# A change to a kernel

A Trainium2 kernel in raw Bass. Each change is traced through the code before it is run; then its result is given, and at the end why.

## The inputs

From the reference program:

~~~python
D_MODEL = 1024
BATCH = 1
SEQ = 1024
DEPTH = 2
HEAD_DIM = 64
A_HEADS = D_MODEL // 4 // HEAD_DIM
A_WIDTH = A_HEADS * HEAD_DIM
B_HEADS = D_MODEL // 2 // (2 * HEAD_DIM)
B_QK = B_HEADS * 2 * HEAD_DIM
B_V = B_HEADS * 2 * HEAD_DIM
C_WIDTH = D_MODEL // 4
MIX_WIDTH = A_WIDTH + B_V + C_WIDTH
IN_COLS = 3 * A_WIDTH + 2 * B_QK + B_V + 3 * C_WIDTH
SPLITS = (A_WIDTH, 2 * A_WIDTH, 3 * A_WIDTH,
          3 * A_WIDTH + B_QK, 3 * A_WIDTH + 2 * B_QK, 3 * A_WIDTH + 2 * B_QK + B_V,
          3 * A_WIDTH + 2 * B_QK + B_V + C_WIDTH, 3 * A_WIDTH + 2 * B_QK + B_V + 2 * C_WIDTH)
DILATED_PATTERNS = ((128, 1), (512, 4), (2048, 16))
Q_BLOCK = 128
CONV_WIDTH = 3
D_FF = ((8 * D_MODEL // 3 + 127) // 128) * 128
ROPE_THETA = 500000.0
ROPE_FRACTION = 4
NORM_EPS = 1e-6
SUBLN_EPS = 1e-5
kernel_name = "hybrid_dilated_diffattn_shortconv_block"
_drawn_inputs = setup_inputs
def setup_inputs(seed: int = 0) -> dict:
    key = jax.random.key(seed)
    ks = jax.random.split(key, 16)
    def nrm(k, shape, scale):
        return jax.random.normal(k, shape, jnp.float32) * scale
    return {
        "x": nrm(ks[0], (BATCH, SEQ, D_MODEL), 1.0),
        "positions": jnp.tile(jnp.arange(SEQ, dtype=jnp.int32)[None, :], (BATCH, 1)),
        "norm_mix_g": 1.0 + nrm(ks[1], (DEPTH, D_MODEL), 0.05),
        "w_in": nrm(ks[2], (DEPTH, D_MODEL, IN_COLS), D_MODEL ** -0.5),
        "lambda_q1": nrm(ks[3], (DEPTH, HEAD_DIM), 0.1),
        "lambda_k1": nrm(ks[4], (DEPTH, HEAD_DIM), 0.1),
        "lambda_q2": nrm(ks[5], (DEPTH, HEAD_DIM), 0.1),
        "lambda_k2": nrm(ks[6], (DEPTH, HEAD_DIM), 0.1),
        "subln_g": 1.0 + nrm(ks[7], (DEPTH, 2 * HEAD_DIM), 0.05),
        "conv_mix_w": nrm(ks[8], (DEPTH, CONV_WIDTH, C_WIDTH), CONV_WIDTH ** -0.5),
        "w_out": nrm(ks[9], (DEPTH, MIX_WIDTH, D_MODEL), MIX_WIDTH ** -0.5),
        "norm_ffn_g": 1.0 + nrm(ks[10], (DEPTH, D_MODEL), 0.05),
        "w_up": nrm(ks[11], (DEPTH, D_MODEL, 2 * D_FF), D_MODEL ** -0.5),
        "conv_ffn_w": nrm(ks[12], (DEPTH, CONV_WIDTH, D_FF), CONV_WIDTH ** -0.5),
        "w_down": nrm(ks[13], (DEPTH, D_FF, D_MODEL), D_FF ** -0.5),
        "final_g": 1.0 + nrm(ks[14], (D_MODEL,), 0.05),
    }
def setup_inputs(seed=0):
    import zlib
    import numpy as np
    out = dict(_drawn_inputs(seed))
    spreads = {}
    factors = {}
    for name, (base, spread) in spreads.items():
        noise = np.random.default_rng([zlib.crc32(name.encode()), seed]).standard_normal(out[name].shape)
        drawn = base * np.exp(spread * noise) if base else spread * noise
        out[name] = __import__('jax').numpy.asarray(drawn.astype(out[name].dtype))
    for name, factor in factors.items():
        out[name] = (out[name] * factor).astype(out[name].dtype)
    return out
~~~

## The kernel

This version passes the check below. Parts that the changes do not touch are left out, as marked.

~~~python
import math
from contextlib import ExitStack
import numpy as np
import concourse.bass as bass
import concourse.mybir as mybir
P = 128
D_MODEL = 1024
SEQ = 1024
DEPTH = 2
HEAD_DIM = 64
A_UNITS = D_MODEL // 4 // P
B_UNITS = D_MODEL // 2 // P
C_UNITS = D_MODEL // 4 // P
D_FF = ((8 * D_MODEL // 3 + 127) // 128) * 128
F_TILES = D_FF // P
KT = D_MODEL // P
QB = SEQ // P
HALF = 512
TAPS = 3
DILATED = ((128, 1), (512, 4), (2048, 16))
ROPE_DIMS = HEAD_DIM // 4
ROPE_THETA = 500000.0
ROPE_PAIRS = ROPE_DIMS // 2
CHUNKS = P // ROPE_PAIRS
CHUNK = SEQ // CHUNKS
NORM_EPS, SUBLN_EPS = 1e-6, 1e-5
SCALE = HEAD_DIM ** -0.5
NEG = -1e30
MIX_UNITS = A_UNITS + B_UNITS + C_UNITS
LAYER_TILES = 4 * MIX_UNITS + 3 * F_TILES
TILES = DEPTH * LAYER_TILES
W_SLOTS = 2
SQUARES_BEHIND = 3
DOWN_PAIRS = 3
FILLED = 4
V_FFN_G, V_NEXT_G = 0, KT
V_CONV_MIX = 2 * KT
V_CONV_FFN = V_CONV_MIX + TAPS * C_UNITS
V_SUBLN = V_CONV_FFN + TAPS * F_TILES
V_LAMBDA = V_SUBLN + 1
V_LAM_INIT = V_LAMBDA + 4
V_ONE_LESS = V_LAM_INIT + 1
V_NEG_LAM = V_ONE_LESS + 1
V_SUBLN_SCALED = V_NEG_LAM + 1
NV = V_SUBLN_SCALED + 1
TWO_PI = 2 * math.pi
TURN_A = 6.28125
TURN_B = float(np.float32(int((TWO_PI - TURN_A) * 2 ** 20) / 2 ** 20))
TURN_C = TWO_PI - TURN_A - TURN_B
ROUNDER = 1.5 * 2 ** 23
SIN_END = 3.1415925
class Seen:
    def __init__(self):
        self.count = {}
    def __call__(self, semaphore, n=1):
        self.count[semaphore] = self.count.get(semaphore, 0) + n
        return self.count[semaphore]
    def settle(self, engine):
        for semaphore, n in self.count.items():
            if n:
                engine.wait_ge(semaphore, n).then_inc(semaphore, -n)
                self.count[semaphore] = 0
def build(nc, x_t, positions, stream, vectors, first_g, frequency, identity, masks, out_t):
    f32, f32r, bf16, i32 = (mybir.dt.float32, mybir.dt.float32r, mybir.dt.bfloat16, mybir.dt.int32)
    ALU, ACT = mybir.AluOpType, mybir.ActivationFunctionType
    ctx = ExitStack()
    with ctx:
        def sbuf(name, shape, dtype=f32):
            return ctx.enter_context(nc.sbuf_tensor(name, shape, dtype))
        def sem(name):
            return ctx.enter_context(nc.semaphore(name))
        h = sbuf("h", [P, KT, SEQ])
        x_hi = sbuf("x_hi", [P, KT, SEQ], f32r)
        x_lo = sbuf("x_lo", [P, KT, SEQ], f32r)
        stage = sbuf("stage", [P, W_SLOTS, D_MODEL])
        w_hi = sbuf("w_hi", [P, W_SLOTS, D_MODEL], f32r)
        w_lo = sbuf("w_lo", [P, W_SLOTS, D_MODEL], f32r)
        mix_hi = sbuf("mix_hi", [P, SEQ], f32r)
        mix_lo = sbuf("mix_lo", [P, SEQ], f32r)
        q_cur, k_cur = sbuf("q_cur", [P, SEQ]), sbuf("k_cur", [P, SEQ])
        v_cur = sbuf("v_cur", [P, QB, P])
        q_next, k_next = sbuf("q_next", [P, SEQ]), sbuf("k_next", [P, SEQ])
        v_next = sbuf("v_next", [P, SEQ])
        shuffled = sbuf("shuffled", [P, SEQ])
        prob = sbuf("prob", [P, 2, 2, SEQ])
# ... lines 86 to 90 left out
        cos_t, sin_t = sbuf("cos_t", [P, SEQ]), sbuf("sin_t", [P, SEQ])
        eye, ones = sbuf("eye", [P, P]), sbuf("ones", [P, P])
        mask = sbuf("mask", [P, 3, SEQ], bf16)
        vec = sbuf("vec", [P, DEPTH, NV])
        lay = sbuf("lay", [P, NV])
        gain = sbuf("gain", [P, KT])
        freq = sbuf("freq", [P, 1])
        taps = sbuf("taps", [P, 2 * TAPS])
        lam = sbuf("lam", [P, 2 * DEPTH])
        lam_exp = sbuf("lam_exp", [P, 2 * DEPTH])
        neg_top = sbuf("neg_top", [P, 2, 2])
        total, share = sbuf("total", [P, 2, 2]), sbuf("share", [P, 2, 2])
        head_sums = sbuf("head_sums", [P, QB])
        rs = sbuf("rs", [P, 4, QB])
        ps = ctx.enter_context(nc.psum_tensor("ps", [P, 8, HALF], f32))
        squares = (q_cur[:, :], k_cur[:, :], prob[:, 0, 1, :], prob[:, 1, 1, :])
        diagonal = prob[:, 0, 0, :]
        heads_flat = heads[:, :, :].rearrange("p b d -> p (b d)")
        place, angle, turns, minus_sin, plus_sin, cosine = (
            heads_flat[:, n * CHUNK:(n + 1) * CHUNK] for n in range(6))
        def bank(b, n=1):
            return ps[:, b:b + n, :].rearrange("p b t -> p (b t)")
        PROJ, SCORE, TURNED, HEAD = 0, 2, 6, 7
        DOWN = SCORE
        SPARE = SCORE + 2
        stage_full = [sem(f"stage_full{s}") for s in range(W_SLOTS)]
        stage_free = sem("stage_free")
        w_ready, w_free = sem("w_ready"), sem("w_free")
        pool_seq = sem("pool_seq")
        vectors_in, gain_in = sem("vectors_in"), sem("gain_in")
        eye_in, masks_in = sem("eye_in"), sem("masks_in")
        pos_in, tables_in = sem("pos_in"), sem("tables_in")
        x_in = [sem(f"x_in{m}") for m in range(KT)]
        lam_ready = sem("lam_ready")
        dve_seq, act_seq = sem("dve_seq"), sem("act_seq")
        x_lo_ready = sem("x_lo_ready")
        half_done, half_free = sem("half_done"), sem("half_free")
        down_done, down_free = sem("down_done"), sem("down_free")
        mix_ready = sem("mix_ready")
        h_new = sem("h_new")
        x_hi_ready, x_hi_kept = sem("x_hi_ready"), sem("x_hi_kept")
        squares_ready, squares_used = sem("squares_ready"), sem("squares_used")
        sum_done = sem("sum_done")
        diag_ready = sem("diag_ready")
        spread_done = sem("spread_done")
        rstd_ready = sem("rstd_ready")
        cur_ready = sem("cur_ready")
        next_ready, next_free = sem("next_ready"), sem("next_free")
# ... lines 139 to 151 left out
        angle_ready, tables_free = sem("angle_ready"), sem("tables_free")
        lam_summed = sem("lam_summed")
        lam_exped = sem("lam_exped")
# ... lines 155 to 157 left out
        def _(sp):
            seen = Seen()
            sp.dma_start(vec[:, :, :].rearrange("p l v -> p (l v)"), vectors).then_inc(vectors_in, 16)
            rounds = stream.rearrange("(r s) p n -> r s p n", s=W_SLOTS)
            with sp.Fori(0, TILES // W_SLOTS) as r:
                for s in range(W_SLOTS):
                    sp.wait_ge(stage_free, seen(stage_free))
                    sp.dma_start(stage[:, s, :], rounds[bass.ds(r, 1), s, :, :].rearrange("o p n -> (o p) n"))\
                      .then_inc(stage_full[s], 16)
                seen.settle(sp)
            for m in range(KT):
                sp.wait_ge(out_ready, m + 1)
                sp.dma_start(out_t[m * P:(m + 1) * P, :], h[:, m, :]).then_inc(out_done, 16)
            sp.wait_ge(out_done, 16 * KT)
        @block.gpsimd
        def _(pool):
            seen = Seen()
            pool.sem_inc(stage_free, W_SLOTS)
            with pool.Fori(0, TILES // W_SLOTS):
                for s in range(W_SLOTS):
                    pool.wait_ge(stage_full[s], seen(stage_full[s], 16))
                    pool.wait_ge(w_free, seen(w_free))
                    pool.tensor_copy(w_hi[:, s, :], stage[:, s, :]).then_inc(pool_seq, 1)
                    pool.wait_ge(pool_seq, seen(pool_seq))
                    pool.tensor_tensor(w_lo[:, s, :], stage[:, s, :], w_hi[:, s, :].bitcast(f32), ALU.subtract)\
                        .then_inc(pool_seq, 1)
                    pool.wait_ge(pool_seq, seen(pool_seq))
                    pool.sem_inc(w_ready, 1)
                    pool.sem_inc(stage_free, 1)
                seen.settle(pool)
        @block.tensor
        def _(pe):
            seen = Seen()
            slot = [0]
            def next_slot():
                s = slot[0]
                slot[0] = (s + 1) % W_SLOTS
                return s
            def three_pass(out, slices, moving, start, stop):
                (s, w), (hi, lo) = slices, moving
                first = pe.matmul(out, w_hi[:, s, w], hi, start=start, stop=False)
                pe.matmul(out, w_hi[:, s, w], lo, start=False, stop=False)
                return first, pe.matmul(out, w_lo[:, s, w], hi, start=False, stop=stop)
            def project_half(s, n):
                t = slice(n * HALF, (n + 1) * HALF)
                if n == 0:
                    pe.wait_ge(w_ready, seen(w_ready))
                pe.wait_ge(half_free, seen(half_free))
                for k in range(KT):
                    begun, last = three_pass(bank(PROJ + n), (s, slice(k * P, (k + 1) * P)),
                                             (x_hi[:, k, t], x_lo[:, k, t]), k == 0, k == KT - 1)
                    if n == 0 and k == 0:
                        begun.then_inc(w_free, 1)
                last.then_inc(half_done, 1)
            def project():
                s = next_slot()
                for n in range(2):
                    project_half(s, n)
            def down(last=False):
                pairs = 2 if last else DOWN_PAIRS
                s = next_slot()
                pe.wait_ge(w_ready, seen(w_ready))
                pe.wait_ge(mix_ready, seen(mix_ready))
                if last:
                    pe.wait_ge(down_free, seen(down_free))
                for m in range(KT):
                    pe.wait_ge(down_free, seen(down_free))
                    for n in range(2):
                        t = slice(n * HALF, (n + 1) * HALF)
                        begun, ended = three_pass(bank(DOWN + 2 * (m % pairs) + n), (s, slice(m * P, (m + 1) * P)),
                                                  (mix_hi[:, t], mix_lo[:, t]), True, True)
                        if m == 0 and n == 0:
                            begun.then_inc(w_free, 1)
                    ended.then_inc(down_done, 1)
                    if last and m >= SQUARES_BEHIND:
                        sum_squares(m - SQUARES_BEHIND)
                if last:
                    pe.sem_inc(down_free, 1)
            def sum_squares(m):
                pe.wait_ge(squares_ready, seen(squares_ready))
                for b in range(QB):
                    last = pe.matmul(ps[:, HEAD, b:b + 1], squares[m % 4][:, b * P:(b + 1) * P], ones[:, 0:1],
                                     start=m == 0 and b == 0, stop=m == KT - 1, skip_group_check=True)
                if m == KT - 1:
                    last.then_inc(sum_done, 1)
                elif m < KT - 4:
                    last.then_inc(squares_used, 1)
            def spread():
                pe.wait_ge(diag_ready, seen(diag_ready))
                for n in range(2):
                    last = pe.matmul(bank(SCORE + n), ones[:, :], diagonal[:, n * HALF:(n + 1) * HALF],
                                     start=True, stop=True)
                last.then_inc(spread_done, 1)
            def start_normed():
                slots = (next_slot(), next_slot())
                banks = (PROJ, SPARE)
                pe.wait_ge(half_free, seen(half_free, 2))
                for s, first_bank in zip(slots, banks):
                    pe.wait_ge(w_ready, seen(w_ready))
                    for k in range(KT):
                        w = slice(k * P, (k + 1) * P)
                        if s == slots[0]:
                            pe.wait_ge(x_hi_ready, seen(x_hi_ready))
                        for n in range(2):
                            t = slice(n * HALF, (n + 1) * HALF)
                            begun = pe.matmul(bank(first_bank + n), w_hi[:, s, w], x_hi[:, k, t],
                                              start=k == 0, stop=False)
                            if s == slots[0] and k == 0 and n == 0:
                                begun.then_inc(w_free, 1)
                            pe.matmul(bank(first_bank + n), w_lo[:, s, w], x_hi[:, k, t], start=False, stop=False)
                        if s == slots[0] and 1 <= k <= SQUARES_BEHIND:
                            sum_squares(KT - SQUARES_BEHIND + k - 1)
                for s, first_bank in zip(slots, banks):
                    for k in range(KT):
                        w = slice(k * P, (k + 1) * P)
                        if s == slots[0]:
                            pe.wait_ge(x_lo_ready, seen(x_lo_ready))
                        for n in range(2):
                            last = pe.matmul(bank(first_bank + n), w_hi[:, s, w], x_lo[:, k, n * HALF:(n + 1) * HALF],
                                             start=False, stop=k == KT - 1)
                            if k == KT - 1:
                                last.then_inc(half_done, 1)
                            elif s == slots[1] and k == 0 and n == 0:
                                last.then_inc(w_free, 1)
                    if s == slots[0]:
                        spread()
            def scores(i, j):
# ... lines 285 to 289 left out
                for n in range(0, keys, HALF):
                    wide = min(HALF, keys - n)
                    last = pe.matmul(ps[:, SCORE + 2 * j + n // HALF, 0:wide], q_cur[rows, i * P:(i + 1) * P],
                                     k_cur[rows, n:n + wide], start=True, stop=True)
                last.then_inc(score_done, 1)
            def turn(source, blocks):
                for b in range(blocks):
                    last = pe.transpose(ps[:, TURNED, b * P:(b + 1) * P], source[:, b * P:(b + 1) * P], eye[:, :])
                last.then_inc(turned_done, 1)
            def groups(i, dilated):
                return [(j, b, min(4, i + 1 - b)) for j in ((1, 0) if dilated else (0,)) for b in range(0, i + 1, 4)]
            def start_attend(i, dilated):
                j, b, blocks = groups(i, dilated)[0]
                pe.wait_ge(prob_ready, seen(prob_ready))
                turn(prob[:, i % 2, j, b * P:], blocks)
# ... lines 305 to 319 left out
            def turn_v():
                pe.wait_ge(v_ready, seen(v_ready))
                for b in range(QB):
                    last = pe.transpose(ps[:, TURNED + b // 4, (b % 4) * P:(b % 4 + 1) * P],
                                        v_next[:, b * P:(b + 1) * P], eye[:, :])
                last.then_inc(v_turned, 1)
            def turn_heads():
                pe.wait_ge(heads_ready, seen(heads_ready))
                for b in range(QB):
                    last = pe.transpose(ps[:, SCORE + b // 4, (b % 4) * P:(b % 4 + 1) * P], heads[:, b, :], eye[:, :])
                last.then_inc(heads_turned, 1)
            def unit(dilated):
                for i in range(QB):
# ... lines 333 to 348 left out
                project_half(s, 0)
                turn_heads()
                project_half(s, 1)
                down()
            pe.wait_ge(lam_ready, seen(lam_ready))
            pe.matmul(ps[:, TURNED, 0:2 * DEPTH], ones[:, :], lam[:, :], start=True, stop=True).then_inc(lam_summed, 1)
            for m in range(KT - SQUARES_BEHIND):
                sum_squares(m)
            pe.wait_ge(eye_in, 16)
            seen.settle(pe)
            with pe.Fori(0, DEPTH):
                start_normed()
                project()
                seen.settle(pe)
# ... lines 363 to 380 left out
                        project()
                        project()
                        down()
                    seen.settle(pe)
                down(last=True)
                seen.settle(pe)
            for m in range(KT - SQUARES_BEHIND, KT):
                sum_squares(m)
            spread()
        @block.scalar
        def _(act):
            seen = Seen()
            def square_tile(m, loaded):
                if loaded:
                    act.wait_ge(x_in[m], 16)
                else:
                    act.wait_ge(h_new, seen(h_new))
                if m >= 4:
                    act.wait_ge(squares_used, seen(squares_used))
                act.activation(squares[m % 4], h[:, m, :], ACT.Square).then_inc(squares_ready, 1)
            def head_tile(m):
                act.activation(x_hi[:, m, :], h[:, m, :], ACT.Copy, scale=gain[:, m:m + 1]).then_inc(act_seq, 1)
                act.wait_ge(act_seq, seen(act_seq))
                act.sem_inc(x_hi_ready, 1)
                act.sem_inc(x_hi_kept, 1)
            def prepare(loaded=False):
                for m in range(KT):
                    square_tile(m, loaded)
                    if SQUARES_BEHIND + 1 <= m < KT - 1:
                        head_tile(m - SQUARES_BEHIND - 1)
                for m in range(KT - SQUARES_BEHIND - 2, KT):
                    head_tile(m)
            def keep_rstd():
                act.wait_ge(spread_done, seen(spread_done))
                act.activation(rstd_all[:, :], bank(SCORE, 2), ACT.Copy).then_inc(rstd_ready, 1)
            def keep_turned(out):
                act.wait_ge(turned_done, seen(turned_done))
                act.activation(out, ps[:, TURNED, 0:out.shape[-1]], ACT.Copy).then_inc(turned_out, 1)
            def keep_v():
                act.wait_ge(v_turned, seen(v_turned))
                act.activation(v_cur[:, :, :].rearrange("p b d -> p (b d)"), bank(TURNED, 2), ACT.Copy)\
                   .then_inc(v_kept, 1)
            def keep_next():
                for new, cur in ((q_next, q_cur), (k_next, k_cur)):
                    act.wait_ge(next_ready, seen(next_ready))
                    act.activation(cur[:, :], new[:, :], ACT.Copy).then_inc(act_seq, 1)
                    act.wait_ge(act_seq, seen(act_seq))
                act.sem_inc(cur_ready, 1)
                act.sem_inc(next_free, 1)
            def keep_head(i, dilated):
                act.wait_ge(head_done, seen(head_done))
                if dilated:
                    for j in range(2):
                        dims = slice(HEAD_DIM * j, HEAD_DIM * (j + 1))
                        act.activation(heads[:, i, dims], ps[:, HEAD, dims], ACT.Copy, scale=share[:, i % 2, j:j + 1])\
                           .then_inc(act_seq, 1)
                        act.wait_ge(act_seq, seen(act_seq))
                else:
                    act.activation(heads[:, i, :], ps[:, HEAD, 0:P], ACT.Copy).then_inc(act_seq, 1)
                    act.wait_ge(act_seq, seen(act_seq))
                    act.activation(square[:, :], ps[:, HEAD, 0:P], ACT.Square, accum_out=head_sums[:, i:i + 1])\
                       .then_inc(act_seq, 1)
                    act.wait_ge(act_seq, seen(act_seq))
                act.sem_inc(head_free, 1)
            def exps(i, j, dilated):
                scores = prob[:, i % 2, j, 0:(i + 1) * P]
                more = {} if dilated else {"accum_out": total[:, i % 2, j:j + 1]}
                act.wait_ge(top_ready, seen(top_ready))
                act.activation(scores, scores, ACT.Exp, bias=neg_top[:, i % 2, j:j + 1], scale=-1.0, **more)\
                   .then_inc(exp_done, 1)
            def keep_hi(source):
                act.wait_ge(value_ready, seen(value_ready))
                act.activation(mix_hi[:, :], source, ACT.Copy).then_inc(hi_ready, 1)
            def unit(dilated, next_attends=True):
                keep_v()
                exps(0, 1, dilated)
# ... lines 457 to 472 left out
            def conv_center(out, tap):
                act.wait_ge(gate_ready, seen(gate_ready))
                act.activation(out, padded[:, TAPS - 1:], ACT.Copy, scale=tap).then_inc(gate_used, 1)
            def hidden(f):
                conv_center(k_next[:, :], taps[:, TAPS * (f % 2) + 2:TAPS * (f % 2) + 3])
                act.wait_ge(conv_ready, seen(conv_ready))
                act.activation(k_next[:, :], k_next[:, :], ACT.Silu).then_inc(silu_done, 1)
                keep_hi(k_next[:, :])
            act.sem_inc(head_free, 1)
            act.dma_start(place.bitcast(i32), positions).then_inc(pos_in, 16)
            act.dma_start(freq[:, :], frequency).then_inc(pos_in, 16)
            act.dma_start(gain[:, :], first_g).then_inc(gain_in, 16)
            for m in range(KT):
                act.dma_start(h[:, m, :], x_t[m * P:(m + 1) * P, :]).then_inc(x_in[m], 16)
            act.dma_start(eye[:, :], identity).then_inc(eye_in, 16)
            act.dma_start(mask[:, :, :].rearrange("p m t -> p (m t)"), masks).then_inc(masks_in, 16)
            act.wait_ge(angle_ready, seen(angle_ready))
            for wave, out in ((turns, minus_sin), (angle, plus_sin), (place, cosine)):
                act.activation(out, wave, ACT.Sin).then_inc(act_seq, 1)
            act.wait_ge(act_seq, seen(act_seq, 3))
            act.wait_ge(tables_free, 1)
            for head in (0, HEAD_DIM):
                for row, table, source in ((head, sin_t, minus_sin), (head + ROPE_PAIRS, sin_t, plus_sin),
                                           (head, cos_t, cosine), (head + ROPE_PAIRS, cos_t, cosine)):
                    act.dma_start(table[row:row + ROPE_PAIRS, :], source).then_inc(tables_in, 16)
            act.wait_ge(gain_in, 16)
            prepare(loaded=True)
            act.wait_ge(lam_summed, seen(lam_summed))
            act.activation(lam_exp[:, :], ps[:, TURNED, 0:2 * DEPTH], ACT.Exp).then_inc(lam_exped, 1)
            seen.settle(act)
            with act.Fori(0, DEPTH):
                keep_rstd()
                keep_next()
                seen.settle(act)
                with act.Fori(0, A_UNITS):
# ... lines 508 to 529 left out
        def _(dve):
            seen = Seen()
            def evacuate(n, out, first_bank=PROJ):
                t = slice(n * HALF, (n + 1) * HALF)
                dve.wait_ge(half_done, seen(half_done))
                dve.tensor_tensor(out[:, t], bank(first_bank + n), rstd_all[:, t], ALU.mult).then_inc(dve_seq, 1)
                dve.wait_ge(dve_seq, seen(dve_seq))
                if first_bank == PROJ:
                    dve.sem_inc(half_free, 1)
            def absorb():
                for m in range(KT):
                    dve.wait_ge(x_hi_kept, seen(x_hi_kept))
                    dve.scalar_tensor_tensor(x_lo[:, m, :], h[:, m, :], gain[:, m:m + 1], x_hi[:, m, :].bitcast(f32),
                                             ALU.mult, ALU.subtract).then_inc(dve_seq, 1)
                    dve.wait_ge(dve_seq, seen(dve_seq))
                    dve.sem_inc(x_lo_ready, 1)
            def add_down(m, pairs=DOWN_PAIRS):
                dve.wait_ge(down_done, seen(down_done))
                dve.tensor_tensor(h[:, m, :], bank(DOWN + 2 * (m % pairs), 2), h[:, m, :], ALU.add)\
                   .then_inc(dve_seq, 1)
                dve.wait_ge(dve_seq, seen(dve_seq))
                dve.sem_inc(down_free, 1)
            def add_last_down(g):
                dve.tensor_copy(gain[:, :], lay[:, g:g + KT]).then_inc(dve_seq, 1)
                dve.wait_ge(dve_seq, seen(dve_seq))
                for m in range(KT):
                    add_down(m, 2)
                    dve.sem_inc(h_new, 1)
# ... lines 558 to 575 left out
            def start_norm():
                dve.wait_ge(sum_done, seen(sum_done))
                y = rsqrt(ps[:, HEAD, 0:QB], D_MODEL, NORM_EPS)
                for b in range(QB):
                    dve.tensor_scalar(diagonal[:, b * P:(b + 1) * P], eye[:, :], y[:, b:b + 1], None, ALU.mult)\
                       .then_inc(dve_seq, 1)
                dve.wait_ge(dve_seq, seen(dve_seq, QB))
                dve.sem_inc(diag_ready, 1)
                dve.wait_ge(rstd_ready, seen(rstd_ready))
            def rotate(x):
                swap = [p ^ (ROPE_DIMS // 2) for p in range(32)]
                dve.stream_shuffle(shuffled[:, :], x[:, :], swap).then_inc(dve_seq, 1)
                dve.wait_ge(dve_seq, seen(dve_seq))
                dve.tensor_tensor(shuffled[:, :], shuffled[:, :], sin_t[:, :], ALU.mult).then_inc(dve_seq, 1)
                dve.wait_ge(dve_seq, seen(dve_seq))
                dve.tensor_tensor(x[:, :], x[:, :], cos_t[:, :], ALU.mult).then_inc(dve_seq, 1)
                dve.wait_ge(dve_seq, seen(dve_seq))
                dve.tensor_tensor(x[:, :], x[:, :], shuffled[:, :], ALU.add).then_inc(dve_seq, 1)
                dve.wait_ge(dve_seq, seen(dve_seq))
                dve.sem_inc(next_ready, 1)
# ... lines 596 to 636 left out
            def keep_lo(source, gain=1.0):
                dve.wait_ge(hi_ready, seen(hi_ready))
                dve.scalar_tensor_tensor(mix_lo[:, :], source, gain, mix_hi[:, :].bitcast(f32),
                                         ALU.mult, ALU.subtract).then_inc(dve_seq, 1)
                dve.wait_ge(dve_seq, seen(dve_seq))
                dve.sem_inc(mix_ready, 1)
# ... lines 643 to 675 left out
            def conv_taps(out, tap):
                dve.wait_ge(gate_used, seen(gate_used))
                for back in (1, 2):
                    dve.scalar_tensor_tensor(out[:, :], padded[:, TAPS - 1 - back:TAPS - 1 - back + SEQ],
                                             tap(TAPS - 1 - back), out[:, :], ALU.mult, ALU.add).then_inc(dve_seq, 1)
                    dve.wait_ge(dve_seq, seen(dve_seq))
            def hidden(f, down=True, up_bank=PROJ):
                for n in range(2):
                    evacuate(n, padded[:, TAPS - 1:])
# ... lines 685 to 692 left out
                dve.wait_ge(silu_done, seen(silu_done))
                dve.tensor_tensor(k_next[:, :], k_next[:, :], q_next[:, :], ALU.mult).then_inc(dve_seq, 1)
                dve.wait_ge(dve_seq, seen(dve_seq))
                dve.sem_inc(value_ready, 1)
                keep_lo(k_next[:, :])
            dve.memset(ones[:, :], 1.0).then_inc(dve_seq, 1)
            dve.wait_ge(dve_seq, seen(dve_seq))
            dve.memset(padded[:, 0:TAPS - 1], 0.0).then_inc(dve_seq, 1)
            dve.wait_ge(dve_seq, seen(dve_seq))
            dve.sem_inc(half_free, 2)
            dve.sem_inc(down_free, DOWN_PAIRS)
            dve.sem_inc(w_free, 1)
            dve.wait_ge(vectors_in, 16)
            for layer in range(DEPTH):
                for n in range(2):
                    c = V_LAMBDA + 2 * n
                    dve.tensor_tensor(lam[:, 2 * layer + n:2 * layer + n + 1], vec[:, layer, c:c + 1],
                                      vec[:, layer, c + 1:c + 2], ALU.mult).then_inc(dve_seq, 1)
                    dve.wait_ge(dve_seq, seen(dve_seq))
            dve.sem_inc(lam_ready, 1)
            dve.wait_ge(pos_in, 32)
            dve.tensor_copy(angle, place.bitcast(i32)).then_inc(dve_seq, 1)
            dve.wait_ge(dve_seq, seen(dve_seq))
            dve.tensor_scalar(angle, angle, freq[:, 0:1], None, ALU.mult).then_inc(dve_seq, 1)
            dve.wait_ge(dve_seq, seen(dve_seq))
            dve.tensor_scalar(turns, angle, 1 / TWO_PI, None, ALU.mult).then_inc(dve_seq, 1)
            dve.wait_ge(dve_seq, seen(dve_seq))
            dve.tensor_scalar(turns, turns, ROUNDER, None, ALU.add).then_inc(dve_seq, 1)
            dve.wait_ge(dve_seq, seen(dve_seq))
            dve.tensor_scalar(turns, turns, -ROUNDER, None, ALU.add).then_inc(dve_seq, 1)
            dve.wait_ge(dve_seq, seen(dve_seq))
            for part in (TURN_A, TURN_B, TURN_C):
                dve.scalar_tensor_tensor(angle, turns, -part, angle, ALU.mult, ALU.add).then_inc(dve_seq, 1)
                dve.wait_ge(dve_seq, seen(dve_seq))
            dve.tensor_scalar(angle, angle, -SIN_END, SIN_END, ALU.max, ALU.min).then_inc(dve_seq, 1)
            dve.wait_ge(dve_seq, seen(dve_seq))
            dve.tensor_scalar(turns, angle, -1.0, None, ALU.mult).then_inc(dve_seq, 1)
            dve.wait_ge(dve_seq, seen(dve_seq))
            dve.tensor_tensor(place, turns, angle, ALU.min).then_inc(dve_seq, 1)
            dve.wait_ge(dve_seq, seen(dve_seq))
            dve.tensor_scalar(place, place, math.pi / 2, None, ALU.add).then_inc(dve_seq, 1)
            dve.wait_ge(dve_seq, seen(dve_seq))
            dve.sem_inc(angle_ready, 1)
            dve.memset(sin_t[:, :], 0.0).then_inc(dve_seq, 1)
            dve.wait_ge(dve_seq, seen(dve_seq))
            dve.memset(cos_t[:, :], 1.0).then_inc(dve_seq, 1)
            dve.wait_ge(dve_seq, seen(dve_seq))
            dve.sem_inc(tables_free, 1)
            dve.wait_ge(lam_exped, seen(lam_exped))
            for layer in range(DEPTH):
                c = slice(V_NEG_LAM, V_NEG_LAM + 1)
                dve.tensor_tensor(vec[:, layer, c], lam_exp[:, 2 * layer + 1:2 * layer + 2],
                                  lam_exp[:, 2 * layer:2 * layer + 1], ALU.subtract).then_inc(dve_seq, 1)
                dve.wait_ge(dve_seq, seen(dve_seq))
                dve.tensor_tensor(vec[:, layer, c], vec[:, layer, c],
                                  vec[:, layer, V_LAM_INIT:V_LAM_INIT + 1], ALU.subtract).then_inc(dve_seq, 1)
                dve.wait_ge(dve_seq, seen(dve_seq))
                dve.tensor_tensor(vec[:, layer, V_SUBLN_SCALED:V_SUBLN_SCALED + 1],
                                  vec[:, layer, V_SUBLN:V_SUBLN + 1],
                                  vec[:, layer, V_ONE_LESS:V_ONE_LESS + 1], ALU.mult).then_inc(dve_seq, 1)
                dve.wait_ge(dve_seq, seen(dve_seq))
            seen.settle(dve)
            with dve.Fori(0, DEPTH) as layer:
# ... lines 756 to 759 left out
                dve.wait_ge(eye_in, 16)
                start_norm()
                for out, first_bank in ((q_next, PROJ), (k_next, SPARE)):
                    for n in range(2):
                        evacuate(n, out, first_bank)
                dve.sem_inc(score_free, 2)
                dve.wait_ge(tables_in, 16 * 8)
                rotate(q_next)
                rotate(k_next)
                dve.wait_ge(masks_in, 16)
                for n in range(2):
                    evacuate(n, v_next)
                dve.sem_inc(v_ready, 1)
# ... lines 773 to 782 left out
                def gate(c, x):
                    dve.tensor_tensor(padded[:, TAPS - 1:], c[:, :], x[:, :], ALU.mult).then_inc(dve_seq, 1)
                    dve.wait_ge(dve_seq, seen(dve_seq))
                    dve.sem_inc(gate_ready, 1)
                def convolve(u, b, c):
                    conv_taps(c, lambda j: lay[:, V_CONV_MIX + TAPS * u + j:V_CONV_MIX + TAPS * u + j + 1])
                    dve.tensor_tensor(heads_flat, b[:, :], c[:, :], ALU.mult).then_inc(dve_seq, 1)
                    dve.wait_ge(dve_seq, seen(dve_seq))
                gate(k_next, v_next)
# ... lines 792 to 808 left out
                def load_taps(at, n):
                    dve.tensor_copy(taps[:, 0:TAPS * n], lay[:, bass.ds(at, TAPS * n)]).then_inc(dve_seq, 1)
                    dve.wait_ge(dve_seq, seen(dve_seq))
# ... lines 812 to 828 left out
def by_feature(a):
    return np.reshape(a, (-1, P)).T
def weight_stream(w_in, w_out, w_up, w_down):
    def projection(w, c):
        return w[:, c:c + P].reshape(KT, P, P).transpose(1, 0, 2).reshape(P, KT * P)
    a_width, b_width, c_width = A_UNITS * P, B_UNITS * P, C_UNITS * P
    units = [[0 + u * P, a_width + u * P, 2 * a_width + u * P] for u in range(A_UNITS)]
    at = 3 * a_width
    units += [[at + u * P, at + b_width + u * P, at + 2 * b_width + u * P] for u in range(B_UNITS)]
    at += 3 * b_width
    units += [[at + u * P, at + c_width + u * P, at + 2 * c_width + u * P] for u in range(C_UNITS)]
    tiles = []
    for layer in range(DEPTH):
        tiles += [projection(w_in[layer], c) for c in units[0]]
        for u in range(MIX_UNITS):
            if u + 1 < MIX_UNITS:
                tiles += [projection(w_in[layer], c) for c in units[u + 1]]
            tiles.append(w_out[layer, u * P:(u + 1) * P])
        for f in range(F_TILES):
            tiles += [projection(w_up[layer], f * P), projection(w_up[layer], D_FF + f * P)]
            if f:
                tiles.append(w_down[layer, (f - 1) * P:f * P])
        tiles.append(w_down[layer, (F_TILES - 1) * P:])
    return np.stack(tiles)
def dilated_masks():
    d = np.arange(P)[:, None] + SEQ - P - np.arange(SEQ)[None, :]
    held = sum(((d >= 0) & (d % step == 0) & (d <= window)).astype(np.float32) for window, step in DILATED)
    return np.stack([np.where(d >= 0, 0.0, NEG), np.where(held > 0, 0.0, NEG), held], axis=1)
def kernel(x, positions, norm_mix_g, w_in, lambda_q1, lambda_k1, lambda_q2, lambda_k2, subln_g, conv_mix_w,
# ... lines 858 to 863 left out
        np.asarray(a) for a in (x, positions, norm_mix_g, w_in, lambda_q1, lambda_k1, lambda_q2, lambda_k2,
                                subln_g, conv_mix_w, w_out, norm_ffn_g, w_up, conv_ffn_w, w_down, final_g))
    vectors = np.zeros((P, DEPTH, NV), np.float32)
# ... lines 867 to 872 left out
            v[:, V_CONV_FFN + j:V_SUBLN:TAPS] = by_feature(conv_ffn_w[layer, j])
        v[:, V_SUBLN] = subln_g[layer]
        for n, a in enumerate((lambda_q1, lambda_k1, lambda_q2, lambda_k2)):
            v[:HEAD_DIM, V_LAMBDA + n] = a[layer]
        lam_init = 0.8 - 0.6 * math.exp(-0.3 * layer)
        v[:, V_LAM_INIT], v[:, V_ONE_LESS] = lam_init, 1.0 - lam_init
    freq = (np.float32(ROPE_THETA) ** (-(np.arange(ROPE_PAIRS, dtype=np.float32) * np.float32(2.0) / ROPE_DIMS)))
    chunks = np.reshape(positions, (1, CHUNKS, CHUNK))
    arrays = {
        "x_t": np.ascontiguousarray(x[0].T),
        "positions": np.broadcast_to(chunks, (ROPE_PAIRS, CHUNKS, CHUNK)).reshape(P, CHUNK).copy(),
        "stream": weight_stream(w_in, w_out, w_up, w_down),
        "vectors": vectors.reshape(P, DEPTH * NV),
        "first_g": np.ascontiguousarray(by_feature(norm_mix_g[0])),
        "frequency": np.repeat(freq, CHUNKS)[:, None].astype(np.float32),
        "identity": np.eye(P, dtype=np.float32),
        "masks": dilated_masks().reshape(P, 3 * SEQ).astype(ml_dtypes.bfloat16),
    }
    nc = bacc.Bacc("TRN2", target_bir_lowering=False, num_devices=1)
    ins = [nc.dram_tensor(n, a.shape, mybir.dt.from_np(a.dtype), kind="ExternalInput").ap() for n, a in arrays.items()]
    out = nc.dram_tensor("out_t", (D_MODEL, SEQ), mybir.dt.float32, kind="ExternalOutput").ap()
# ... lines 894 to 897 left out
~~~

## The check

Each version is built for the chip and then run in the instruction-level simulator with its race detector on. The run must end, and the outputs must be finite and agree with the reference within bounds. A version can fail by a data race, a semaphore race, a deadlock, NaN or inf, wrong values, a read of memory that it has not written, or a refusal by the build. The simulator fills memory that was never written with NaN and refuses most reads of bytes that still belong to an earlier tile.

## Change 1, to the kernel above

~~~diff
--- before.py
+++ after.py
@@ -20,8 +20,7 @@
 DILATED = ((128, 1), (512, 4), (2048, 16))
 ROPE_DIMS = HEAD_DIM // 4
 ROPE_THETA = 500000.0
-ROPE_PAIRS = ROPE_DIMS // 2
-CHUNKS = P // ROPE_PAIRS
+CHUNKS = P // ROPE_DIMS
 CHUNK = SEQ // CHUNKS
 NORM_EPS, SUBLN_EPS = 1e-6, 1e-5
 SCALE = HEAD_DIM ** -0.5
@@ -30,7 +29,6 @@
 LAYER_TILES = 4 * MIX_UNITS + 3 * F_TILES
 TILES = DEPTH * LAYER_TILES
 W_SLOTS = 2
-SQUARES_BEHIND = 3
 DOWN_PAIRS = 3
 FILLED = 4
 V_FFN_G, V_NEXT_G = 0, KT
@@ -60,7 +58,7 @@
             if n:
                 engine.wait_ge(semaphore, n).then_inc(semaphore, -n)
                 self.count[semaphore] = 0
-def build(nc, x_t, positions, stream, vectors, first_g, frequency, identity, masks, out_t):
+def build(nc, x_t, positions, stream, vectors, first_g, rope, identity, masks, out_t):
     f32, f32r, bf16, i32 = (mybir.dt.float32, mybir.dt.float32r, mybir.dt.bfloat16, mybir.dt.int32)
     ALU, ACT = mybir.AluOpType, mybir.ActivationFunctionType
     ctx = ExitStack()
@@ -94,7 +92,7 @@
         vec = sbuf("vec", [P, DEPTH, NV])
         lay = sbuf("lay", [P, NV])
         gain = sbuf("gain", [P, KT])
-        freq = sbuf("freq", [P, 1])
+        turn_by = sbuf("turn_by", [P, 2])
         taps = sbuf("taps", [P, 2 * TAPS])
         lam = sbuf("lam", [P, 2 * DEPTH])
         lam_exp = sbuf("lam_exp", [P, 2 * DEPTH])
@@ -103,11 +101,11 @@
         head_sums = sbuf("head_sums", [P, QB])
         rs = sbuf("rs", [P, 4, QB])
         ps = ctx.enter_context(nc.psum_tensor("ps", [P, 8, HALF], f32))
-        squares = (q_cur[:, :], k_cur[:, :], prob[:, 0, 1, :], prob[:, 1, 1, :])
+        squares = (q_cur[:, :], k_cur[:, :], q_next[:, :], k_next[:, :], v_next[:, :], prob[:, 0, 1, :],
+                   prob[:, 1, 0, :], prob[:, 1, 1, :])
         diagonal = prob[:, 0, 0, :]
         heads_flat = heads[:, :, :].rearrange("p b d -> p (b d)")
-        place, angle, turns, minus_sin, plus_sin, cosine = (
-            heads_flat[:, n * CHUNK:(n + 1) * CHUNK] for n in range(6))
+        place, angle, turns, sine, cosine = (heads_flat[:, n * CHUNK:(n + 1) * CHUNK] for n in range(5))
         def bank(b, n=1):
             return ps[:, b:b + n, :].rearrange("p b t -> p (b t)")
         PROJ, SCORE, TURNED, HEAD = 0, 2, 6, 7
@@ -129,7 +127,7 @@
         mix_ready = sem("mix_ready")
         h_new = sem("h_new")
         x_hi_ready, x_hi_kept = sem("x_hi_ready"), sem("x_hi_kept")
-        squares_ready, squares_used = sem("squares_ready"), sem("squares_used")
+        squares_ready, sums_ready = sem("squares_ready"), sem("sums_ready")
         sum_done = sem("sum_done")
         diag_ready = sem("diag_ready")
         spread_done = sem("spread_done")
@@ -172,19 +170,52 @@
         @block.gpsimd
         def _(pool):
             seen = Seen()
+            def split(s):
+                pool.wait_ge(stage_full[s], seen(stage_full[s], 16))
+                pool.wait_ge(w_free, seen(w_free))
+                pool.tensor_copy(w_hi[:, s, :], stage[:, s, :]).then_inc(pool_seq, 1)
+                pool.wait_ge(pool_seq, seen(pool_seq))
+                pool.tensor_tensor(w_lo[:, s, :], stage[:, s, :], w_hi[:, s, :].bitcast(f32), ALU.subtract)\
+                    .then_inc(pool_seq, 1)
+                pool.wait_ge(pool_seq, seen(pool_seq))
+                pool.sem_inc(w_ready, 1)
+                pool.sem_inc(stage_free, 1)
+            def add_squares(m, other):
+                pool.tensor_tensor(squares[m], squares[m], squares[other], ALU.add).then_inc(pool_seq, 1)
+                pool.wait_ge(pool_seq, seen(pool_seq))
+            def start_sums():
+                for m in (0, 2, 4):
+                    pool.wait_ge(squares_ready, seen(squares_ready, 2))
+                    add_squares(m, m + 1)
+                pool.sem_inc(sums_ready, 1)
+            def end_sums():
+                pool.wait_ge(squares_ready, seen(squares_ready, 2))
+                add_squares(6, 7)
+                pool.sem_inc(sums_ready, 1)
+                add_squares(0, 2)
+                pool.sem_inc(sums_ready, 1)
+            def sublayer(tiles, last=False):
+                start_sums()
+                split(1)
+                end_sums()
+                seen.settle(pool)
+                with pool.Fori(0, (tiles - 2) // W_SLOTS):
+                    for s in range(W_SLOTS):
+                        split(s)
+                    seen.settle(pool)
+                if not last:
+                    split(0)
             pool.sem_inc(stage_free, W_SLOTS)
-            with pool.Fori(0, TILES // W_SLOTS):
-                for s in range(W_SLOTS):
-                    pool.wait_ge(stage_full[s], seen(stage_full[s], 16))
-                    pool.wait_ge(w_free, seen(w_free))
-                    pool.tensor_copy(w_hi[:, s, :], stage[:, s, :]).then_inc(pool_seq, 1)
-                    pool.wait_ge(pool_seq, seen(pool_seq))
-                    pool.tensor_tensor(w_lo[:, s, :], stage[:, s, :], w_hi[:, s, :].bitcast(f32), ALU.subtract)\
-                        .then_inc(pool_seq, 1)
-                    pool.wait_ge(pool_seq, seen(pool_seq))
-                    pool.sem_inc(w_ready, 1)
-                    pool.sem_inc(stage_free, 1)
+            split(0)
+            seen.settle(pool)
+            with pool.Fori(0, DEPTH - 1):
+                sublayer(4 * MIX_UNITS)
+                sublayer(3 * F_TILES)
                 seen.settle(pool)
+            sublayer(4 * MIX_UNITS)
+            sublayer(3 * F_TILES, last=True)
+            start_sums()
+            end_sums()
         @block.tensor
         def _(pe):
             seen = Seen()
@@ -229,19 +260,15 @@
                         if m == 0 and n == 0:
                             begun.then_inc(w_free, 1)
                     ended.then_inc(down_done, 1)
-                    if last and m >= SQUARES_BEHIND:
-                        sum_squares(m - SQUARES_BEHIND)
                 if last:
                     pe.sem_inc(down_free, 1)
-            def sum_squares(m):
-                pe.wait_ge(squares_ready, seen(squares_ready))
-                for b in range(QB):
-                    last = pe.matmul(ps[:, HEAD, b:b + 1], squares[m % 4][:, b * P:(b + 1) * P], ones[:, 0:1],
-                                     start=m == 0 and b == 0, stop=m == KT - 1, skip_group_check=True)
-                if m == KT - 1:
-                    last.then_inc(sum_done, 1)
-                elif m < KT - 4:
-                    last.then_inc(squares_used, 1)
+            def sum_squares():
+                for m in (4, 6, 0):
+                    pe.wait_ge(sums_ready, seen(sums_ready))
+                    for b in range(QB):
+                        last = pe.matmul(ps[:, HEAD, b:b + 1], squares[m][:, b * P:(b + 1) * P], ones[:, 0:1],
+                                         start=m == 4 and b == 0, stop=m == 0, skip_group_check=True)
+                last.then_inc(sum_done, 1)
             def spread():
                 pe.wait_ge(diag_ready, seen(diag_ready))
                 for n in range(2):
@@ -265,8 +292,8 @@
                             if s == slots[0] and k == 0 and n == 0:
                                 begun.then_inc(w_free, 1)
                             pe.matmul(bank(first_bank + n), w_lo[:, s, w], x_hi[:, k, t], start=False, stop=False)
-                        if s == slots[0] and 1 <= k <= SQUARES_BEHIND:
-                            sum_squares(KT - SQUARES_BEHIND + k - 1)
+                        if s == slots[1] and k == KT // 2:
+                            sum_squares()
                 for s, first_bank in zip(slots, banks):
                     for k in range(KT):
                         w = slice(k * P, (k + 1) * P)
@@ -352,8 +379,6 @@
                 down()
             pe.wait_ge(lam_ready, seen(lam_ready))
             pe.matmul(ps[:, TURNED, 0:2 * DEPTH], ones[:, :], lam[:, :], start=True, stop=True).then_inc(lam_summed, 1)
-            for m in range(KT - SQUARES_BEHIND):
-                sum_squares(m)
             pe.wait_ge(eye_in, 16)
             seen.settle(pe)
             with pe.Fori(0, DEPTH):
@@ -384,8 +409,7 @@
                     seen.settle(pe)
                 down(last=True)
                 seen.settle(pe)
-            for m in range(KT - SQUARES_BEHIND, KT):
-                sum_squares(m)
+            sum_squares()
             spread()
         @block.scalar
         def _(act):
@@ -395,9 +419,7 @@
                     act.wait_ge(x_in[m], 16)
                 else:
                     act.wait_ge(h_new, seen(h_new))
-                if m >= 4:
-                    act.wait_ge(squares_used, seen(squares_used))
-                act.activation(squares[m % 4], h[:, m, :], ACT.Square).then_inc(squares_ready, 1)
+                act.activation(squares[m], h[:, m, :], ACT.Square).then_inc(squares_ready, 1)
             def head_tile(m):
                 act.activation(x_hi[:, m, :], h[:, m, :], ACT.Copy, scale=gain[:, m:m + 1]).then_inc(act_seq, 1)
                 act.wait_ge(act_seq, seen(act_seq))
@@ -406,9 +428,9 @@
             def prepare(loaded=False):
                 for m in range(KT):
                     square_tile(m, loaded)
-                    if SQUARES_BEHIND + 1 <= m < KT - 1:
-                        head_tile(m - SQUARES_BEHIND - 1)
-                for m in range(KT - SQUARES_BEHIND - 2, KT):
+                    if KT // 2 <= m < KT - 1:
+                        head_tile(m - KT // 2)
+                for m in range(KT // 2 - 1, KT):
                     head_tile(m)
             def keep_rstd():
                 act.wait_ge(spread_done, seen(spread_done))
@@ -480,25 +502,24 @@
                 keep_hi(k_next[:, :])
             act.sem_inc(head_free, 1)
             act.dma_start(place.bitcast(i32), positions).then_inc(pos_in, 16)
-            act.dma_start(freq[:, :], frequency).then_inc(pos_in, 16)
+            act.dma_start(turn_by[:, :], rope).then_inc(pos_in, 16)
             act.dma_start(gain[:, :], first_g).then_inc(gain_in, 16)
             for m in range(KT):
                 act.dma_start(h[:, m, :], x_t[m * P:(m + 1) * P, :]).then_inc(x_in[m], 16)
             act.dma_start(eye[:, :], identity).then_inc(eye_in, 16)
             act.dma_start(mask[:, :, :].rearrange("p m t -> p (m t)"), masks).then_inc(masks_in, 16)
             act.wait_ge(angle_ready, seen(angle_ready))
-            for wave, out in ((turns, minus_sin), (angle, plus_sin), (place, cosine)):
+            for wave, out in ((turns, sine), (place, cosine)):
                 act.activation(out, wave, ACT.Sin).then_inc(act_seq, 1)
-            act.wait_ge(act_seq, seen(act_seq, 3))
+            act.wait_ge(lam_summed, seen(lam_summed))
+            act.activation(lam_exp[:, :], ps[:, TURNED, 0:2 * DEPTH], ACT.Exp).then_inc(lam_exped, 1)
+            act.wait_ge(gain_in, 16)
+            prepare(loaded=True)
+            act.wait_ge(act_seq, seen(act_seq, 2))
             act.wait_ge(tables_free, 1)
             for head in (0, HEAD_DIM):
-                for row, table, source in ((head, sin_t, minus_sin), (head + ROPE_PAIRS, sin_t, plus_sin),
-                                           (head, cos_t, cosine), (head + ROPE_PAIRS, cos_t, cosine)):
-                    act.dma_start(table[row:row + ROPE_PAIRS, :], source).then_inc(tables_in, 16)
-            act.wait_ge(gain_in, 16)
-            prepare(loaded=True)
-            act.wait_ge(lam_summed, seen(lam_summed))
-            act.activation(lam_exp[:, :], ps[:, TURNED, 0:2 * DEPTH], ACT.Exp).then_inc(lam_exped, 1)
+                for table, source in ((sin_t, sine), (cos_t, cosine)):
+                    act.dma_start(table[head:head + ROPE_DIMS, :], source).then_inc(tables_in, 16)
             seen.settle(act)
             with act.Fori(0, DEPTH):
                 keep_rstd()
@@ -699,6 +720,11 @@
             dve.wait_ge(dve_seq, seen(dve_seq))
             dve.memset(padded[:, 0:TAPS - 1], 0.0).then_inc(dve_seq, 1)
             dve.wait_ge(dve_seq, seen(dve_seq))
+            dve.memset(sin_t[:, :], 0.0).then_inc(dve_seq, 1)
+            dve.wait_ge(dve_seq, seen(dve_seq))
+            dve.memset(cos_t[:, :], 1.0).then_inc(dve_seq, 1)
+            dve.wait_ge(dve_seq, seen(dve_seq))
+            dve.sem_inc(tables_free, 1)
             dve.sem_inc(half_free, 2)
             dve.sem_inc(down_free, DOWN_PAIRS)
             dve.sem_inc(w_free, 1)
@@ -713,7 +739,7 @@
             dve.wait_ge(pos_in, 32)
             dve.tensor_copy(angle, place.bitcast(i32)).then_inc(dve_seq, 1)
             dve.wait_ge(dve_seq, seen(dve_seq))
-            dve.tensor_scalar(angle, angle, freq[:, 0:1], None, ALU.mult).then_inc(dve_seq, 1)
+            dve.tensor_scalar(angle, angle, turn_by[:, 0:1], None, ALU.mult).then_inc(dve_seq, 1)
             dve.wait_ge(dve_seq, seen(dve_seq))
             dve.tensor_scalar(turns, angle, 1 / TWO_PI, None, ALU.mult).then_inc(dve_seq, 1)
             dve.wait_ge(dve_seq, seen(dve_seq))
@@ -732,12 +758,9 @@
             dve.wait_ge(dve_seq, seen(dve_seq))
             dve.tensor_scalar(place, place, math.pi / 2, None, ALU.add).then_inc(dve_seq, 1)
             dve.wait_ge(dve_seq, seen(dve_seq))
+            dve.tensor_scalar(turns, angle, turn_by[:, 1:2], None, ALU.mult).then_inc(dve_seq, 1)
+            dve.wait_ge(dve_seq, seen(dve_seq))
             dve.sem_inc(angle_ready, 1)
-            dve.memset(sin_t[:, :], 0.0).then_inc(dve_seq, 1)
-            dve.wait_ge(dve_seq, seen(dve_seq))
-            dve.memset(cos_t[:, :], 1.0).then_inc(dve_seq, 1)
-            dve.wait_ge(dve_seq, seen(dve_seq))
-            dve.sem_inc(tables_free, 1)
             dve.wait_ge(lam_exped, seen(lam_exped))
             for layer in range(DEPTH):
                 c = slice(V_NEG_LAM, V_NEG_LAM + 1)
@@ -763,7 +786,7 @@
                     for n in range(2):
                         evacuate(n, out, first_bank)
                 dve.sem_inc(score_free, 2)
-                dve.wait_ge(tables_in, 16 * 8)
+                dve.wait_ge(tables_in, 16 * 4)
                 rotate(q_next)
                 rotate(k_next)
                 dve.wait_ge(masks_in, 16)
@@ -876,15 +899,17 @@
             v[:HEAD_DIM, V_LAMBDA + n] = a[layer]
         lam_init = 0.8 - 0.6 * math.exp(-0.3 * layer)
         v[:, V_LAM_INIT], v[:, V_ONE_LESS] = lam_init, 1.0 - lam_init
-    freq = (np.float32(ROPE_THETA) ** (-(np.arange(ROPE_PAIRS, dtype=np.float32) * np.float32(2.0) / ROPE_DIMS)))
+    half = ROPE_DIMS // 2
+    freq = (np.float32(ROPE_THETA) ** (-(np.arange(half, dtype=np.float32) * np.float32(2.0) / ROPE_DIMS)))
+    rope = np.stack([np.tile(freq, 2), np.repeat([-1.0, 1.0], half)], axis=1).astype(np.float32)
     chunks = np.reshape(positions, (1, CHUNKS, CHUNK))
     arrays = {
         "x_t": np.ascontiguousarray(x[0].T),
-        "positions": np.broadcast_to(chunks, (ROPE_PAIRS, CHUNKS, CHUNK)).reshape(P, CHUNK).copy(),
+        "positions": np.broadcast_to(chunks, (ROPE_DIMS, CHUNKS, CHUNK)).reshape(P, CHUNK).copy(),
         "stream": weight_stream(w_in, w_out, w_up, w_down),
         "vectors": vectors.reshape(P, DEPTH * NV),
         "first_g": np.ascontiguousarray(by_feature(norm_mix_g[0])),
-        "frequency": np.repeat(freq, CHUNKS)[:, None].astype(np.float32),
+        "rope": np.repeat(rope, CHUNKS, axis=0),
         "identity": np.eye(P, dtype=np.float32),
         "masks": dilated_masks().reshape(P, 3 * SEQ).astype(ml_dtypes.bfloat16),
     }
~~~

### Trace

1. The diff, in order.
   - Constants: `CHUNKS = P // ROPE_DIMS` = 8, so `CHUNK` = 128. `SQUARES_BEHIND` and `ROPE_PAIRS` go.
   - `build` takes `rope` for `frequency`, and `turn_by` [P, 2] replaces `freq`.
   - `squares` grows from 4 to 8 buffers. The `heads_flat` slices become place, angle, turns, sine, cosine.
   - `squares_used` becomes `sums_ready`.
   - Pool: weight splitting is regrouped into `split` and `sublayer`, with additions of squares.
   - PE: `sum_squares` takes three summed tiles, and its call sites move.
   - ACT: `square_tile` loses a wait, and `prepare` uses KT // 2. In the prologue `prepare` and `lam_exp` move ahead of `act.wait_ge(act_seq, seen(act_seq, 2))`, and there are four table DMAs.
   - DVE: the table memsets move earlier, a sign multiply is added, and `tables_in` is awaited at 64.
   - Host: `rope` and `positions` are rebuilt.

2. Weight tiles and slots. MIX_UNITS = 2+4+2 = 8, so a mix sublayer has 32 tiles; D_FF = 2816, so F_TILES = 22 and the FFN has 66.
   - Pool issues `split(0)` once. The mix sublayer then does split(1), 15 trips of two, and split(0): 32 tiles, ending with the next sublayer's first.
   - The FFN has 32 trips. The last sublayer does split(1) plus 64, which with the earlier split(0) makes 66.
   - Slots alternate 0, 1, 0, 1 throughout, and the total is 196 = TILES. SP's stage order matches.

3. Does Pool deadlock with PE?
   - The first `split(0)` uses the `w_free` increment from DVE. `start_sums` needs six squares, which ACT makes from `x_in` without waiting on Pool.
   - `split(1)` needs `w_free` from the first matmul of `start_normed`, which needs `half_free` 2, `w_ready` 1 and `x_hi_ready` 1. ACT issues head_tile(0) after square 4, with no wait on Pool.
   - PE then wants slot 1's `w_ready`, given by `split(1)`. At k = 4 of slot 1 it wants `sums_ready` three times, given once by `start_sums` before `split(1)` and twice by `end_sums` right after. No cycle closes.

4. The sums. Pool adds 0+=1, 2+=3, 4+=5 and signals 1; 6+=7 and signals 2; 0+=2 and signals 3.
   - PE consumes squares[4] at 1, squares[6] at 2 and squares[0] at 3. All eight tiles are counted once.
   - Every add is followed by a `pool_seq` wait, so PE and the next add read landed bytes. Operands are f32 in SBUF, which GpSimd may access.
   - In PSUM, `start` is set only at m == 4, b == 0 in HEAD. Later columns overwrite where the bit is clear and then accumulate, as the Trainium skill's page on PSUM describes for `first_mm`.

5. Do the new buffers clash with live values?
   - `q_next` and `k_next` hold the last FFN product. `keep_lo` has read `k_next` before `mix_ready`, and PE's last down and DVE's `h_new` follow, so the squares come later.
   - DVE's `evacuate` into `q_next` follows `sum_done`, which follows all the adds. `keep_next` overwrites `q_cur` after `keep_rstd`, so after `spread_done`; `spread` needs `diag_ready`, given after `sum_done`.
   - `diagonal` is prob[:, 0, 0], which is not in `squares`. These accesses close.

6. The rope tables. Partition = dim·8 + chunk, 16·8 = 128.
   - `np.tile(freq, 2)` gives each dim its frequency, and the sign is −1 for dims 0–7 and +1 for 8–15. `turns = angle·sign` gives the signed sine, and the clamp keeps its range.
   - Each DMA moves a [128, 128] source to [16, 1024], the same bytes in the same order. Four DMAs give 64.
   - `turn_by` arrives under `pos_in` 32 before its first use, and the memsets precede `tables_free`. No fault here.

7. ACT's prologue counts, by hand. The two lines `act.activation(out, wave, ACT.Sin).then_inc(act_seq, 1)` add 2 to `act_seq`, and no `seen(act_seq...)` has counted them. The old code had `act.wait_ge(act_seq, seen(act_seq, 3))` straight after, so the tally agreed before `prepare`. Now `prepare(loaded=True)` runs first. The question is what head_tile's wait then proves.
   - head_tile(0): Copy into `x_hi[:, 0, :]`, then `act.wait_ge(act_seq, seen(act_seq))` is `wait_ge(act_seq, 1)`. The first Sin alone satisfies it. Both Sins stand ahead of the Copy, so the semaphore reads 2 before the Copy ends.
   - head_tile(3): the wait is for 4, and 2 Sins + heads 0 and 1 give 4. Heads 2 and 3 may both be in flight.
   - head_tile(7): the wait is for 8, met by 2 + 6 heads; heads 6 and 7 are unproven.
   - Only the later `seen(act_seq, 2)` asks for 10, the true total, so nothing hangs and `settle` ends at zero.

8. Does anything else order the write before its readers? After the early wait come `act.sem_inc(x_hi_ready, 1)` and `act.sem_inc(x_hi_kept, 1)`.
   - These are sequencer work, not attached to the Copy. The Trainium skill's PSUM page states that the sequencer only waits for earlier instructions to be dispatched, so such an increment can fire while the engine instruction runs.
   - PE then passes `pe.wait_ge(x_hi_ready, seen(x_hi_ready))` and its matmul reads `x_hi[:, 0, t]`. Its other waits are `half_free`, `w_ready` (split(0) needs no ACT result), `eye_in` and `lam_ready`, none of which follows the Copy.
   - `absorb` on DVE reads `x_hi[:, m, :]` after `x_hi_kept` only. For m = 7 no later ACT signal stands in either path before the read.
   - The bytes are thus written by ACT and read by PE and DVE with nothing between them.

9. Is this a semaphore race instead? All `act_seq` increments come from ACT engine instructions in one strict FIFO, and ACT alone waits on it. The increment meeting each wait is determinate, only two too early. What is unordered is the access to `x_hi`.

10. Remaining places. `lam_exp` reads TURNED after `lam_summed`, and no sum_squares is needed before it. Pool's final `start_sums` and `end_sums` match the final PE `sum_squares()`. No other fault was found. Some loop code is left out, but the prologue path is printed.

11. Weighing: the forecast is a data race on `x_hi` in the first `prepare`, between ACT's Copy and the reads by PE's `start_normed` and DVE's `absorb`. The missing order holds on every schedule, and wrong or NaN operands could only follow from it.

Verdict before the run: it fails with a data race (chance of passing: 4 in 100).

### Result

The version read memory that it had not written, or went out of bounds.

~~~text
RuntimeError: Attempt to read data for sbuf tensor x_hi (id: 7) accessed memory that's uninitialized
~~~

## Trying a fix

Steps 7 and 8 found it. The tensor named in the message, `x_hi` (id: 7), is released by `x_hi_ready` and `x_hi_kept` before its Copy lands, because two Sin increments stay uncounted. The wait for 2 must precede `prepare(loaded=True)`; the table DMAs may stay behind it.

~~~diff
--- before.py
+++ after.py
@@ -512,9 +512,9 @@
             for wave, out in ((turns, sine), (place, cosine)):
                 act.activation(out, wave, ACT.Sin).then_inc(act_seq, 1)
+            act.wait_ge(act_seq, seen(act_seq, 2))
             act.wait_ge(lam_summed, seen(lam_summed))
             act.activation(lam_exp[:, :], ps[:, TURNED, 0:2 * DEPTH], ACT.Exp).then_inc(lam_exped, 1)
             act.wait_ge(gain_in, 16)
             prepare(loaded=True)
-            act.wait_ge(act_seq, seen(act_seq, 2))
             act.wait_ge(tables_free, 1)
             for head in (0, HEAD_DIM):
~~~

The Sins are counted first, so the eight head waits ask for 3 to 10 and each covers its own Copy. The total stays 10, and the sources of the table DMAs are still proven written. The moved wait depends only on the Sins, so it adds no cycle. The remaining risk is a second fault among the reused square buffers or Pool's regrouped loops, parts of whose surroundings are left out. Chance of passing: 89 in 100.

The patched version passed the check.

The patched version passed, so the run confirms that with both Sins counted before `prepare` no reader of `x_hi` runs ahead; it was not run on a chip. The patch cures the fault: each head wait now covers its own Copy. It gives up only the deferred wait, so ACT issues `lam_exp` and the squares after both Sins complete. The table DMAs keep their later place.

## Why change 1 failed

The deciding rule comes from the Trainium skill's PSUM page: a sequencer increment can fire before an earlier engine instruction completes, so a wait or an explicit drain ahead of it has to prove that instruction done. Before the change, `act.wait_ge(act_seq, seen(act_seq, 3))` stood ahead of `prepare` and kept the tally exact. A chip would be exposed too: it could read stale SBUF (not run).

The trace in hindsight. Steps 7 and 8 reached the cause and its lines. Step 11 went wrong in choosing the class: it called the gap a data race and said that wrong or NaN operands "could only follow from it". It did not ask what `x_hi` held before the Copy. The only printed write of `x_hi` is the Copy in `head_tile`, and the prologue's `prepare` makes its first calls, so a reader ahead of the Copy finds memory never written, which the stated check refuses. Which of the two reports comes first is not settled by the code alone, but the early read on unwritten bytes deserved weight.

Step 7's sentence that "the semaphore reads 2 before the Copy ends" holds, since ACT is strict FIFO. Its "two lines" are one line that the loop runs twice; the count of 2 stands. Step 5 says that `q_next` and `k_next` hold the last FFN product. By the printed multiply only `k_next` does; `q_next` is a factor, read before `value_ready` is given. Step 5 also says that the accesses close without following `v_next` or `prob[:, 1, 0, :]`, whose earlier uses stand partly in lines left out; for them the passing run speaks, not the trace.

To carry over. When a wait is moved past a helper that counts on the same semaphore, recount all the helper's waits against increments still uncounted. If the buffer it guards has no earlier writer, weigh an unwritten read as well as a race.
